# A change to a kernel

A Trainium2 kernel in Tile. Each change is traced through the code before it is run; then its result is given, and at the end why.

## The inputs

From the reference program:

~~~python
D_MODEL = 1024
BATCH = 1
SEQ = 512
DEPTH = 1
N_MEM = 256
GM_GROUPS = 4
GM_DIM = 128
GM_CHUNK = 128
GM_WIDTH = GM_GROUPS * GM_DIM
DN_HEADS = 4
DN_DK = 128
DN_DV = 128
DN_CHUNK = 64
CONV_W = 4
DN_QK = DN_HEADS * DN_DK
DN_V = DN_HEADS * DN_DV
MIX_WIDTH = GM_WIDTH + DN_V
D_FF = 4 * D_MODEL
XA_HEADS = 4
XA_DIM = D_MODEL // XA_HEADS
EPS = 1e-6
IN_SIZES = (GM_WIDTH, GM_WIDTH, DN_QK, DN_QK, DN_V, DN_V, DN_HEADS, DN_HEADS)
D_IN = 2 * GM_WIDTH + 2 * DN_QK + 2 * DN_V + 2 * DN_HEADS
CONV_WIDTH = D_MODEL
CONV_K = 3
HEAD_DIM = 64
N_Q_HEADS = 8
N_KV_HEADS = 2
GQA_GROUP = N_Q_HEADS // N_KV_HEADS
WINDOW = 128
BLOCK = WINDOW
ROPE_THETA = 10000.0
Q_WIDTH = N_Q_HEADS * HEAD_DIM
KV_WIDTH = N_KV_HEADS * HEAD_DIM
D_FF_2 = 2816
FFN_CONV_K = 3
EPS_2 = 1e-5
IN_SIZES_2 = (CONV_WIDTH, CONV_WIDTH, CONV_WIDTH, Q_WIDTH, KV_WIDTH, KV_WIDTH, D_MODEL, D_MODEL)
IN_WIDTH = sum(IN_SIZES_2)
IN_SPLITS = tuple(int(c) for c in np.cumsum(IN_SIZES_2)[:-1])
def setup_inputs(seed=0):
    out = dict(first_inputs(seed))
    for name, value in second_inputs(seed + 1).items():
        if name != "x":
            out[name + "_2"] = value
    return out
def setup_inputs(seed=0):
    import zlib
    import numpy as np
    out = dict(_drawn_inputs(seed))
    spreads = {}
    factors = {'gm_ln_g': 7.479,
     'gm_ln_b': 6.807,
     'gm_bs': 5.257,
     'dn_onorm': 5.26,
     'norm_xa': 8.0,
     'norm_mem': 8.0,
     'norm_mix_w_2': 2.923,
     'b_attn_out_2': 43.984,
     'sinks_2': 51.584,
     'norm_ffn_w_2': 13.571,
     'ffn_conv_b_2': 18.792,
     'norm_final_w_2': 8.255,
     'norm_ffn': 7.991,
     'b_in_2': 3.647}
    for name, (base, spread) in spreads.items():
        noise = np.random.default_rng([zlib.crc32(name.encode()), seed]).standard_normal(out[name].shape)
        drawn = base * np.exp(spread * noise) if base else spread * noise
        out[name] = __import__('jax').numpy.asarray(drawn.astype(out[name].dtype))
    for name, factor in factors.items():
        out[name] = (out[name] * factor).astype(out[name].dtype)
    return out
~~~

## The kernel

This version passes the check below. Parts that the changes do not touch are left out, as marked.

~~~python
from collections import deque
from contextlib import ExitStack
import numpy as np
import concourse.bass as bass
import concourse.tile as tile
from concourse import mybir
F32 = mybir.dt.float32
F32R = mybir.dt.float32r
I32 = mybir.dt.int32
U8 = mybir.dt.uint8
AF = mybir.ActivationFunctionType
ALU = mybir.AluOpType
AX = mybir.AxisListType
P = 128
T = 512
D = 1024
NSLOT = 67
NRAW, NWS = 4, 5
NSR, NQ = 2, 2
SPREAD = [6, 2]
QD = [2, 4]
PF = [3, 1]
SLOW = [1.5, 1.5, 5.0]
LT = 0.25
L2 = [0.5, 0.2, 1.2]
DEF = [2, 4]
LO = 2
RD = 10
# ... lines 29 to 31 left out
NWO = 5
NPLAIN = 2
VD = 4
WIDE1 = 44
ROT = 2
NEG = -1.0e30
def weight_order():
    seq = []
    seven = set()
    def pair(name, n1, n2):
        assert len(seq) % 8 == 0
        seven.add(len(seq) // 8)
        for n, o in ((n1, 0), (n2, 1), (n1, 1), (n2, 0)):
            for k in range(o, 8, 2):
                seq.append((name, k, n))
    def cols(name, ns, ks):
        for n in ns:
            for k in ks:
                seq.append((name, k, n))
    def rows(name, ks, ns):
        for k in ks:
            for n in ns:
                seq.append((name, k, n))
    r8 = range(8)
    for lo in (12, 8, 16):
        cols("w_in", range(lo, lo + 4), r8)
    rows("w_in", r8, range(4, 8))
    cols("w_in", range(0, 4), r8)
    cols("w_in", range(20, 24), r8)
    cols("xa_wk", r8, r8)
    rows("xa_wv", r8, range(4))
    rows("xa_wv", r8, range(4, 8))
    cols("w_out", range(NWO), range(4))
    cols("w_out", range(NWO), range(4, 8))
    cols("w_out", range(NWO, 8), r8)
    cols("xa_wq", r8, r8)
    cols("xa_wo", range(4), range(6))
    cols("xa_wo", range(4), (6, 7))
    cols("xa_wo", range(4, 8), r8)
    for what, i, g in ffn_order():
        if what == 1 and i < NPLAIN:
            cols("ffn_w1", (2 * i, 2 * i + 1), r8)
        elif what == 1:
            pair("ffn_w1", 2 * i, 2 * i + 1)
        else:
            cols("ffn_w2", [i], range(8 * g, 8 * g + 8))
    cols("w_in_2", [28, 29, 24, 25, 26, 27], r8)
    for i in range(8):
        cols("w_in_2", [8 + i, 16 + i, i], r8)
    cols("w_in_2", [30], r8)
    cols("w_conv_out_2", r8, r8)
    cols("w_in_2", range(31, 38), r8)
    for i in range(8):
        cols("w_in_2", [38 + i], r8)
        cols("w_attn_out_2", [i], range(4))
    cols("w_mix_out_2", r8, r8)
    for g, (a, b) in enumerate(GROUPS2):
        for i in range(a + (1 if g else 0), b + (1 if b < 22 else 0)):
            if i in SEVEN2:
                pair("w_ffn_up_2", i, 22 + i)
            else:
                cols("w_ffn_up_2", [i, 22 + i], r8)
        cols("w_ffn_down_2", r8, range(a, b))
    return seq, seven
def ffn_order():
    for i in range(4):
        yield 1, i, 0
    for g in range(4):
        for n in range(8):
            if g < 3 and n % 4 == 0:
                yield 1, 4 * g + 4 + n // 4, g + 1
            yield 2, n, g
        if g < 3:
            yield 1, 4 * g + 6, g + 1
            yield 1, 4 * g + 7, g + 1
SEVEN2 = {5, 6, 8, 9, 11, 12, 14, 15, 17, 18, 20}
GROUPS2 = [(0, 8), (8, 16), (16, 22)]
COLS = [
    ("norm_mix", 8), ("norm_xa", 8), ("norm_mem", 8), ("norm_ffn", 8), ("norm_final", 8),
    ("norm_mix_w_2", 8), ("norm_ffn_w_2", 8), ("norm_final_w_2", 8),
    ("dn_conv", 48), ("conv_mix_w_2", 24), ("ffn_conv_w_2", 66), ("ffn_conv_b_2", 22),
    ("b_in_2", 46), ("b_attn_out_2", 8), ("dn_onorm", 1), ("dn_dt_bias", 4), ("dn_a_log", 4),
    ("sinks_2", 8), ("inv_freq", 1), ("rope_sign", 1), ("blk16", 8),
]
COFF = {}
_o = 0
for _n, _c in COLS:
    COFF[_n] = (_o, _c)
    _o += _c
NCOLS = _o
CONST = ["ident", "ones", "ut", "mlo", "mhi"]
NCONST = len(CONST) * P + 2 * 256
def build(tc, A, out, stage=99):
    nc = tc.nc
    ctx = ExitStack()
    with ctx:
        ctx.enter_context(tc.manual_schedule(engines={mybir.EngineType.SP}))
        _build(ctx, tc, nc, A, out, stage)
def _build(ctx, tc, nc, A, out, stage):
    cp = ctx.enter_context(tc.tile_pool(name="cp", bufs=1))
    wp = ctx.enter_context(tc.tile_pool(name="wp", bufs=1))
    ap_ = ctx.enter_context(tc.tile_pool(name="ap", bufs=1))
    pp = ctx.enter_context(tc.tile_pool(name="pp", bufs=1, space=bass.MemoryType.PSUM))
    dp = ctx.enter_context(tc.tile_pool(name="dp", bufs=1, space=bass.MemoryType.DRAM))
    V, S, G, PE = nc.vector, nc.scalar, nc.gpsimd, nc.tensor
    cnt = [0]
    def nm(s):
        cnt[0] += 1
        return f"{s}_{cnt[0]}"
    def t2(dt=F32, shape=(P, T)):
        return ap_.tile(list(shape), dt, tag="t2", bufs=NSLOT, name=nm("t2"))
    def ch(dt=F32):
        return ap_.tile([P, 4, P], dt, tag="t2", bufs=NSLOT, name=nm("ch"))
    def tmp(shape=(P, T)):
        return ap_.tile(list(shape), F32, tag="t2", bufs=NSLOT, name=nm("tmp"))
    def tiny(n, dt=F32):
        return ap_.tile([P, n], dt, tag="tiny", bufs=40, name=nm("tiny"))
    def tinyc(n):
        return ap_.tile([P, n], F32, tag=nm("tinyc"), bufs=1, name=nm("tinyc"))
    def bank(kind="mm"):
        return pp.tile([P, T], F32, tag=kind, bufs=4, name=nm(kind))
    def bank4():
        return pp.tile([P, 4, P], F32, tag="sm", bufs=4, name=nm("sm"))
    colt = cp.tile([P, NCOLS], F32, name="colt")
    nc.sync.dma_start(out=colt, in_=A["cols"])
    cst = cp.tile([P, NCONST], F32, name="cst")
    cm = {n: cst[:, i * P:(i + 1) * P] for i, n in enumerate(CONST)}
    amask = cst[:, len(CONST) * P:].rearrange("p (a b) -> p a b", a=2)
    invm = cp.tile([P, 1, P], U8, name="invm")
    wab = cp.tile([P, 64], F32, name="wab")
    def load_x():
        r = []
        for k in range(8):
            xt = ap_.tile([P, T], F32, tag="t2", bufs=NSLOT, name=nm("res"))
            nc.sync.dma_start(out=xt, in_=A["xT"][k])
            r.append(xt)
            yield r
    def col(name, i=0, n=1):
        o = COFF[name][0] + i
        return colt[:, o:o + n]
    ident = cm["ident"]
    ones = cm["ones"]
    ones_r = cp.tile([P, P], F32R, name="ones_r")
# ... lines 175 to 178 left out
    def prefetch(u, ahead, split_ahead):
        for v in range(u, min(u + ahead, nu - 1) + 1):
            if v not in wraw:
                r = wp.tile([P, 1024], F32, tag="raw", bufs=NRAW, name=nm("raw"))
# ... lines 183 to 186 left out
        for v in range(u, min(u + split_ahead, nu - 1) + 1):
            if v in seven:
                sevens(v, v > u)
            elif v not in wsp and v - 1 not in seven:
                r = wraw[v]
                hi = wp.tile([P, 1024], F32R, tag="whi", bufs=NWS, name=nm("whi"))
                lo = wp.tile([P, 1024], F32R, tag="wlo", bufs=NWS, name=nm("wlo"))
# ... lines 194 to 206 left out
    def load_raw(u, ahead):
        for v in range(u, min(u + ahead, nu - 1) + 1):
            if v not in wraw:
                r = wp.tile([P, 1024], F32, tag="raw", bufs=NRAW, name=nm("raw"))
                nc.sync.dma_start(out=r, in_=A["wts"][v])
                wraw[v] = r
    sevp = {}
    def sevens(u, later):
        if u not in sevp:
            load_raw(u, 1)
            sevp[u] = seven_steps(u)
        n = SPREAD[0] if later else len(sevp[u][1])
        todo = sevp[u][1]
        for j in range(min(n, len(todo))):
            if later:
                defer(SPREAD[1] * j, lambda todo=todo: todo and todo.pop(0)())
            else:
                todo.pop(0)()
    def seven_steps(u):
        r0, r1 = wraw[u], wraw[u + 1]
        wd = lambda dt, tag, b: wp.tile([P, 1024], dt, tag=tag, bufs=b, name=nm(tag))
# ... lines 228 to 230 left out
        def s75():
            t["s75"] = wd(F32, "sraw", NSR)
            V.tensor_tensor(t["s75"].rearrange("p (a b) -> p a b", a=2), r3,
                            r1[:, T:].unsqueeze(1).to_broadcast([P, 2, T]), op=ALU.add)
        def hi(n, src):
            def f():
                s = src()
                w = s.shape[-1]
                t[n] = (wd(F32R, "whi", NWS), wd(F32R, "wlo", NWS)) if w > T else (t2(F32R), t2(F32R))
                S.copy(t[n][0], s)
            return f
        def lo(n, src):
            def f():
                V.tensor_sub(t[n][1], src(), t[n][0].bitcast(F32))
            return f
        def s6():
            t["s64"] = wd(F32, "sraw", NSR)
            V.tensor_add(t["s64"][:, :T], t["s75"][:, T:], r0[:, :T])
        def s4():
            V.tensor_add(t["s64"][:, T:], t["s64"][:, :T], r1[:, :T])
        def both(*fs):
            def f():
                for g in fs:
                    g()
            return f
        def end():
            h = lambda n, j: tuple(a[:, j * T:(j + 1) * T] for a in t[n])
            op.update({1: h("a", 0), 4: h("a", 1), 7: h("s75s", 0), 5: h("s75s", 1),
                       6: h("s64s", 0), 3: h("s64s", 1), 2: t["b"]})
# ... lines 260 to 269 left out
    SEVEN = [(1, "B11", 0, 0), (5, "V1", 2, 0), (2, "B21", 1, 0), (7, "V7", 2, 1), (3, "B22", 3, 0),
             (6, "V6", 1, 1), (4, "T4", 3, 1)]
    def pairg(name, n1, n2, ops, then, kind="mm"):
        i = wst["i"]
        flush(i)
        u = i // 8
        assert i % 8 == 0 and u in seven and order[i] == (name, 0, n1) and order[i + 4] == (name, 1, n2)
        sevens(u, False)
        lops, left = sevp.pop(u)
        assert not left
        wraw.pop(u - 1, None)
        wsp.pop(u - 1, None)
        wraw.pop(u)
        wraw.pop(u + 1)
        load_raw(u + 2, 3)
        if u + 2 in seven:
            sevens(u + 2, True)
        else:
            defer(7, lambda: prefetch(u + 2, 0, 0))
        bs = [None] * 4
        H = T // 2
        for j, (l, r, b, h) in enumerate(SEVEN):
            if bs[b] is None:
                bs[b] = bank(kind)
            ps = bs[b][:, h * H:(h + 1) * H]
            whi, wlo = lops[l]
            for p in range(4):
                wst["i"] = i + (4 * j + p) * 16 // 28
                flush(wst["i"])
                ks = slice(p * P, (p + 1) * P)
                mm3(ps, whi[:, ks], wlo[:, ks], *ops[p][r], p == 0, p == 3)
                yield 3 * 0.118
            if j == 1:
                c0 = t2()[:, :H]
                S.copy(c0, bs[0][:, :H])
        wst["i"] = i + 16
        q = wp.tile([P, 1024], F32, tag="q", bufs=NQ, name=nm("q"))
        q4 = q.rearrange("p (a b) -> p a b", a=4)
        bc = lambda a: a.unsqueeze(1).to_broadcast([P, 2, H])
        b3 = lambda n: bs[n].rearrange("p (a b) -> p a b", a=2)
        V.tensor_tensor(q4[:, 0:4:3, :], b3(1), bc(c0), op=ALU.add)
        V.tensor_tensor(q4[:, 1:3, :], b3(2), bc(q4[:, 3, :]), op=ALU.add)
        V.tensor_add(q4[:, 3, :], bs[2][:, :H], q4[:, 2, :])
        V.tensor_tensor(q4[:, 1:3, :], b3(3), q4[:, 1:3, :], op=ALU.add)
        then(q)
    def rights(x, gname, xs):
        H = T // 2
        f = lambda hl, j: (hl[0][:, j * H:(j + 1) * H], hl[1][:, j * H:(j + 1) * H])
        res = [{} for _ in range(len(xs) // 2)]
        steps = []
        def one(p):
            st = {}
            def s0():
                st["a"], st["b"] = t2(), t2()
                S.activation(st["a"], x[2 * p], AF.Copy, scale=col(gname, 2 * p))
                S.activation(st["b"], x[2 * p + 1], AF.Copy, scale=col(gname, 2 * p + 1))
            def s1():
                a, b = st["a"], st["b"]
                st["v"], st["w"] = v, w = t2(), t2()
                V.tensor_sub(v[:, H:], b[:, H:], a[:, H:])
                V.scalar_tensor_tensor(out=w[:, :H], in0=a[:, H:], scalar=1.0, in1=a[:, :H],
                                       op0=ALU.mult, op1=ALU.subtract)
                V.tensor_scalar_mul(v[:, :H], w[:, :H], -1.0)
                V.tensor_sub(w[:, :H], w[:, :H], b[:, H:])
                V.scalar_tensor_tensor(out=w[:, H:], in0=w[:, :H], scalar=-1.0, in1=b[:, :H],
                                       op0=ALU.mult, op1=ALU.subtract)
            def s2():
                vs = split(st["v"])
                ws = split(st["w"])
                res[p].update({"B11": f(xs[2 * p], 0), "B21": f(xs[2 * p + 1], 0), "B22": f(xs[2 * p + 1], 1),
                               "V1": f(vs, 0), "V7": f(vs, 1), "V6": f(ws, 0), "T4": f(ws, 1)})
            return [s0, s1, s2]
        for p in range(len(xs) // 2):
            steps.extend(one(p))
        return res, steps
    late = []
    def defer(n, fn):
        late.append((wst["i"] + n, fn))
        late.sort(key=lambda e: e[0])
    def flush(i=1 << 30):
        while late and late[0][0] <= i:
            late.pop(0)[1]()
# ... lines 352 to 367 left out
    def mm3(ps, ahi, alo, bhi, blo, start, stop):
        PE.matmul(ps, lhsT=ahi, rhs=bhi, start=start, stop=False)
        PE.matmul(ps, lhsT=ahi, rhs=blo, start=False, stop=False)
        PE.matmul(ps, lhsT=alo, rhs=bhi, start=False, stop=stop)
    def ling(name, n, ks, mv, ps, start=True, stop=True, off=0):
        ks = list(ks)
        for k in ks:
            whi, wlo = nxt(name, k, n)
            hi, lo = mv[k - off]
            mm3(ps, whi, wlo, hi, lo, start and k == ks[0], stop and k == ks[-1])
            yield 3 * 0.216 * ps.shape[-1] / T
    def lin(name, n, ks, mv, ps=None, start=True, stop=True, off=0):
        if ps is None:
            ps = bank()
        for _ in ling(name, n, ks, mv, ps, start, stop, off):
            pass
        return ps
    bg = deque()
    def fill(us):
        t = 0.0
        while bg and t < us:
            try:
                d = next(bg[0])
            except StopIteration:
                bg.popleft()
                continue
            if d is None:
                break
            t += d
        return t
    def seq(*gens):
        for g in gens:
            yield from g
    def drive(gens, slow=1.0):
        now = 0.0
        live = [[0.0, g] for g in gens]
        while live:
            for e in live:
                if e[0] <= now:
# ... lines 407 to 410 left out
                    except StopIteration:
                        live.remove(e)
                    break
            else:
                t = fill(0.1)
                now = now + t if t else min(e[0] for e in live)
    def split(src, g=None, shape=(P, T)):
        hi, lo = t2(F32R, shape), t2(F32R, shape)
        split_to(hi, lo, src, g)
        return hi, lo
    def split_to(hi, lo, src, g=None):
        if g is None:
            S.copy(hi, src)
            V.tensor_sub(lo, src, hi.bitcast(F32))
        else:
            S.activation(hi, src, AF.Copy, scale=g)
            V.scalar_tensor_tensor(out=lo, in0=src, scalar=g, in1=hi.bitcast(F32),
                                   op0=ALU.mult, op1=ALU.subtract)
    def zpad():
        zp = ap_.tile([P, T + 4], F32, tag="t2", bufs=NSLOT, name=nm("zp"))
        G.memset(zp[:, 0:4], 0.0)
        return zp
    def rsqrt_g(r, a, lat=0.3):
        t, h = (tiny(a.shape[-1]), tiny(a.shape[-1])) if a.shape[-1] < 64 else (tmp(a.shape), tmp(a.shape))
        al = 0.375 ** 0.5
        V.tensor_scalar(r.bitcast(I32), a.bitcast(I32), -0.5, float(0x5F3759DF),
                        op0=ALU.mult, op1=ALU.add)
        yield 0.0, lat
        V.tensor_mul(t, r, r)
        yield 0.0, lat
        V.scalar_tensor_tensor(out=h, in0=t, scalar=al, in1=a, op0=ALU.mult, op1=ALU.mult)
        yield 0.0, lat
        V.scalar_tensor_tensor(out=t, in0=h, scalar=-1.25 / al, in1=h, op0=ALU.add, op1=ALU.mult)
        yield 0.0, lat
        V.scalar_tensor_tensor(out=r, in0=t, scalar=1.875, in1=r, op0=ALU.add, op1=ALU.mult)
        yield 0.0, lat
        V.tensor_mul(t, r, r)
        yield 0.0, lat
        V.scalar_tensor_tensor(out=t, in0=t, scalar=-0.5, in1=a, op0=ALU.mult, op1=ALU.mult)
        yield 0.0, lat
        V.scalar_tensor_tensor(out=r, in0=t, scalar=1.5, in1=r, op0=ALU.add, op1=ALU.mult)
    def rsqrt_tiny(r, a):
        for _ in rsqrt_g(r, a):
            pass
    def square_acc(acc, src, first, g=None, eng=G):
        dst = acc if first else tmp()
        w = src.shape[-1]
        if g is None:
            S.activation(dst[:, :w], src, AF.Square)
        else:
            S.activation(dst[:, :w], src, AF.Square, scale=g)
        if not first:
            eng.tensor_add(acc[:, :w], acc[:, :w], dst[:, :w])
    def colsum(acc, nt):
        ps = bank4()
        for i in range(nt):
            PE.matmul(ps[:, i, :], lhsT=acc[:, i * P:(i + 1) * P], rhs=ones, start=True, stop=True)
        return ps[:, :nt, 0:1].rearrange("p a b -> p (a b)")
    def row_bc(c, nt, dst=None):
        ps = bank("sm")
        for i in range(nt):
            PE.matmul(ps[:, i * P:(i + 1) * P], lhsT=c[:, i:i + 1].to_broadcast([P, P]),
                      rhs=ident, start=True, stop=True)
        r = dst if dst is not None else ap_.tile([P, T], F32, tag="t2", bufs=NSLOT, name=nm("rbc"))
        S.copy(r[:, :nt * P], ps[:, :nt * P])
        return r
    def rstd_cols(acc, nt, eps):
        s = colsum(acc, nt)
        a = tiny(nt)
        V.tensor_scalar(a, s, 1.0 / D, eps, op0=ALU.mult, op1=ALU.add)
        r = tinyc(nt)
        rsqrt_tiny(r, a)
        return r
    def norm_later(acc, eps, r, at):
        def cols():
            a = tiny(4)
            V.tensor_scalar(a, colsum(acc, 4), 1.0 / D, eps, op0=ALU.mult, op1=ALU.add)
            rsqrt_tiny(r, a)
        defer(at, cols)
    def wide_later(acc, eps, rbt, at, square):
        def part():
            hi, lo = split(acc)
            ps = bank("sm")
            PE.matmul(ps, lhsT=ones_r, rhs=hi, start=True, stop=False)
            PE.matmul(ps, lhsT=ones_r, rhs=lo, start=False, stop=True)
            if square:
                V.tensor_scalar(rbt, ps, 1.0 / D, eps, op0=ALU.mult, op1=ALU.add)
                V.reciprocal(rbt, rbt)
                return
            a = tmp()
            V.tensor_scalar(a, ps, 1.0 / D, eps, op0=ALU.mult, op1=ALU.add)
            step(rsqrt_g(rbt, a))
        def step(g):
            if next(g, None) is not None:
                defer(1, lambda: step(g))
        defer(at, part)
    def acc_tile():
        return ap_.tile([P, T], F32, tag="t2", bufs=NSLOT, name=nm("acc"))
    xs = []
    warm = tinyc(1)
    G.memset(warm, 0.0)
    S.copy(warm, warm)
    acc = acc_tile()
    for k, x in enumerate(load_x()):
        if k == 1:
            prefetch(0, 0, 0)
        if k == X1:
            prefetch(0, 1, 0)
# ... lines 519 to 521 left out
    for k in range(8):
        square_acc(acc, x[k], k == 0, eng=V)
    rc = rstd_cols(acc, 4, 1e-6)
    rb = row_bc(rc, 4)
    nc.sync.dma_start(out=wab, in_=A["wab"])
    def conv4(ps, j, lst):
        zp = zpad()
        V.tensor_mul(zp[:, 4:], ps, rb)
        c = tmp()
        S.activation(c, zp[:, 1:1 + T], AF.Copy, scale=col("dn_conv", 4 * j))
        def rest():
            for i in (1, 2, 3):
                V.scalar_tensor_tensor(out=c, in0=zp[:, 1 + i:1 + i + T], scalar=col("dn_conv", 4 * j + i),
                                       in1=c, op0=ALU.mult, op1=ALU.add)
            defer(DEF[1], last)
        def last():
            o = t2()
            S.activation(o, c, AF.Silu)
            lst.append(o)
        defer(DEF[0], rest)
    kf, qf, vf, gv, gu, gate, ys = [], [], [], [], [], [], []
    def conv_g(lst, n0, j0):
        for h in range(4):
            ps = bank()
            yield from ling("w_in", n0 + h, range(8), xs, ps)
            conv4(ps, j0 + h, lst)
    for _ in conv_g(kf, 12, 4):
# ... lines 549 to 552 left out
    for i in range(4):
        g = ap_.tile([P, T], F32, tag="t2", bufs=NSLOT, name=nm("gm"))
# ... lines 555 to 557 left out
    wabs = cp.tile([P, 8, 16], F32R, name="wabs")
# ... lines 559 to 562 left out
    def v16(t):
        return t.rearrange("p (c e) -> p c e", c=4)
    beta, g16, dec = tinyc(16), tinyc(16), tinyc(32)
    edec, ekd, cd = tinyc(16), tinyc(16), tinyc(16)
    MM, TR = 4 * 0.218, 4 * 0.109
    def decay():
        psab = bank("sm")
        for k in range(8):
            for i in range(2):
                PE.matmul(psab[:16, :], lhsT=wabs[:, k, :], rhs=xs[k][i], start=k == 0 and i == 0,
                          stop=k == 7 and i == 1)
        ab = tmp()
        V.memset(ab, 0.0)
        V.tensor_mul(ab[:16, :], psab[:16, :], rb[:16, :])
        yield 3.4, 1.0
        psT = bank4()
# ... lines 579 to 590 left out
        V.scalar_tensor_tensor(out=b16, in0=a16, scalar=-1.0, in1=a16, op0=ALU.mult, op1=ALU.max)
# ... lines 592 to 612 left out
        V.scalar_tensor_tensor(out=ser, in0=ser, scalar=2.0, in1=b16, op0=ALU.mult, op1=ALU.mult)
        yield 0.0, LT
        V.scalar_tensor_tensor(out=ser, in0=a16, scalar=0.0, in1=ser, op0=ALU.max, op1=ALU.add)
        yield 0.0, LT
        V.tensor_tensor(v16(g16), v16(ser), aneg.unsqueeze(1).to_broadcast([P, 4, 4]), op=ALU.mult)
# ... lines 618 to 632 left out
    dinv = dp.tile([P, 256], F32, name="dinv")
    G.memset(inv, 0.0)
    G.memset(inv[:, 0:256:17], 1.0)
    def prep(c):
# ... lines 637 to 642 left out
        E, ET = ch(), ch()
# ... lines 644 to 665 left out
        V.scalar_tensor_tensor(out=nb, in0=r2, scalar=-1.0, in1=beta[:, c4], op0=ALU.mult, op1=ALU.mult)
        yield 0.0, LT
        V.tensor_mul(nbe, nb, edec[:, c4])
        ps = bank4()
        for h in range(4):
            PE.matmul(ps[:, h, :], lhsT=kf[h][:, cs], rhs=kf[h][:, cs], start=True, stop=True)
        N = E
# ... lines 673 to 675 left out
        dn = dp.tile([4 * 16512], F32, name=nm("dn"))
# ... lines 677 to 684 left out
    def inv16():
        b3 = blk.rearrange("p (i j) -> p i j", i=16)
        x3 = inv.rearrange("p (i j) -> p i j", i=16)
        yield 0.0, 4.0
        for i in range(1, 16):
            pr = tmp((P, 256))[:, :i * i].rearrange("p (a b) -> p a b", a=i)
            V.tensor_tensor(pr, x3[:, 0:i, 0:i], b3[:, i:i + 1, 0:i].to_broadcast([P, i, i]), op=ALU.mult)
            yield 0.0, LT
            V.tensor_reduce(x3[:, 0:i, i:i + 1], pr, axis=AX.X, op=ALU.add)
            yield 0.0, LT
        nc.sync.dma_start(out=dinv, in_=inv)
# ... lines 696 to 719 left out
    def prep2(c):
# ... lines 721 to 733 left out
        ps = bank4()
        for h in range(4):
            PE.matmul(ps[:, h, :], lhsT=N[:, h, :], rhs=U[:, h, :], start=True, stop=True)
        Y = ch()
        S.copy(Y, ps)
        yield MM, 0.9
        ps = bank4()
# ... lines 741 to 745 left out
        for w in (32, 64):
# ... lines 747 to 752 left out
            Y = ch()
# ... lines 754 to 852 left out
        ps = bank4()
# ... lines 854 to 860 left out
    def posts():
        for c in range(4):
            while len(post) <= c:
                yield 0.0, 0.5
            yield from post[c]
    def preps():
        yield from decay()
        while len(kf) < 4:
            yield 0.0, 0.5
        for c in (0, 2):
            yield from both([prep(c), prep(c + 1)])
        yield from inv16()
        for c in (0, 2):
            yield from both([prep2(c), prep2(c + 1)])
    def both(live):
        now = 0.0
        live = [[0.0, g] for g in live]
# ... lines 878 to 909 left out
        def stats(t):
            st = tiny(24)
            for j in range(4):
                V.bn_stats(st[:, 6 * j:6 * j + 6], g4[t][:, j * P:(j + 1) * P])
            for j in range(4):
                V.bn_aggr(mv[:, 8 * t + 2 * j:8 * t + 2 * j + 2], st[:, 6 * j:6 * j + 6])
        def norms():
            for t in range(4):
                for j in range(4):
                    js, e = slice(j * P, (j + 1) * P), slice(4 * t + j, 4 * t + j + 1)
                    S.activation(g4[t][:, js], g4[t][:, js], AF.Identity, scale=rs[:, e], bias=nr[:, e])
                G.tensor_mul(g4[t], g4[t], gmc[0])
                G.tensor_add(g4[t], g4[t], gmc[1])
                gv.append(g4[t])
        def root():
            m2 = mv.rearrange("p (g e) -> p g e", e=2)
            V.tensor_scalar_add(va, m2[:, :, 1:2].rearrange("p a b -> p (a b)"), 1e-6)
            rsqrt_tiny(rs, va)
            V.scalar_tensor_tensor(out=nr, in0=m2[:, :, 0:1].rearrange("p a b -> p (a b)"), scalar=-1.0,
                                   in1=rs, op0=ALU.mult, op1=ALU.mult)
            defer(2, norms)
# ... lines 931 to 933 left out
    def act_g(lst, n0, func):
        for j in range(4):
            ps = bank()
            yield from ling("w_in", n0 + j, range(8), xs, ps)
            t = tmp()
            V.tensor_mul(t, ps, rb)
            g = t2()
            S.activation(g, t, func)
            lst.append(g)
# ... lines 943 to 968 left out
        def part(i):
            hi, lo = t2(F32R), t2(F32R)
            for j in range(2):
                js = slice(j * 256, j * 256 + 256)
                split_to(hi[:, js], lo[:, js], mts[i][:, js], col("norm_mem", 2 * i + j))
                memp.append((hi[:, js], lo[:, js]))
                square_acc(accm, mts[i][:, js], i == 0 and j == 0)
        def root():
            rcm = rstd_cols(accm, 2, 1e-6)
            defer(6, lambda: memc.extend((rcm, row_bc(rcm, 2))))
# ... lines 979 to 1007 left out
    def wout_g():
        for n in range(NWO):
            ps = bank("mm" if n < 4 else "sm")
            yield from ling("w_out", n, range(4), ys, ps, stop=False)
            wo1.append(ps)
# ... lines 1013 to 1020 left out
    acc = acc_tile()
    pss = [lin("w_out", n, range(4, 8), ys, ps=wo1[n], start=False) for n in range(NWO)]
    xs2 = []
    for n in range(8):
        ps = pss[n] if n < NWO else lin("w_out", n, range(8), ys)
# ... lines 1026 to 1036 left out
    def q_g():
        for n in range(8):
            ps = bank()
            yield from ling("xa_wq", n, range(8), xs, ps)
            qq.append(split(ps))
    def head(h):
# ... lines 1043 to 1047 left out
        for tp in range(2):
            ps = bank("sm")
            p3 = ps.rearrange("p (a b) -> p a b", a=2)
            for a in range(2):
                ts = slice((2 * tp + a) * P, (2 * tp + a + 1) * P)
                for j in range(2):
                    mm3(p3[:, a, :], qs[j][0][:, ts], qs[j][1][:, ts], KT[2 * h + j][0], KT[2 * h + j][1],
                        j == 0, j == 1)
            mx = tiny(2)
# ... lines 1057 to 1060 left out
            pr = t2().rearrange("p (a b) -> p a b", a=2)
            sm = tiny(2)
            for a in range(2):
                S.activation(pr[:, a, :], p3[:, a, :], AF.Exp, scale=rs16[:, 2 * tp + a:2 * tp + a + 1],
                             bias=mx[:, a:a + 1], accum_out=sm[:, a:a + 1])
            yield 0.0, L2[2]
            V.reciprocal(sm, sm)
            yield 0.0, L2[1]
            for a in range(2):
                V.tensor_scalar_mul(pr[:, a, :], pr[:, a, :], sm[:, a:a + 1])
            pm.append(pr)
        yield 0.0, 1.0
        pT = []
        for m in range(2):
            ps = bank("sm")
            for t in range(4):
                PE.transpose(ps[:, t * P:(t + 1) * P], pm[t // 2][:, t % 2, m * P:(m + 1) * P], ident)
# ... lines 1078 to 1080 left out
        for j in range(2):
            ps = bank("sm")
            vs = slice((h % 2) * 256 + j * P, (h % 2) * 256 + (j + 1) * P)
            for m in range(2):
# ... lines 1085 to 1089 left out
    def wo_g():
        while len(os_) < 6:
            yield None
        for n in range(4):
            ps = bank()
            yield from ling("xa_wo", n, range(6), os_, ps, stop=False)
            wo1.append(ps)
    bg.append(q_g())
    bg.append(wo_g())
    drive([seq(head(0), head(2)), seq(head(1), head(3))], SLOW[1])
    fill(1e9)
    pss = [lin("xa_wo", n, (6, 7), os_, ps=wo1[n], start=False) for n in range(4)]
    acc = acc_tile()
    xs2 = []
    for n in range(8):
        ps = pss[n] if n < 4 else lin("xa_wo", n, range(8), os_)
        V.tensor_add(x[n], x[n], ps)
        xs2.append(split(x[n], col("norm_ffn", n)))
        square_acc(acc, x[n], n == 0, eng=V if n == 7 else G)
    if stage == 2:
        return dump(nc, x, out)
    xs = xs2
    rb2 = acc_tile()
    wide_later(acc, 1e-6, rb2, WIDE1, True)
    rops, steps = rights(x, "norm_ffn", xs)
    for j, f in enumerate(steps):
        defer(1 + VD * (j // 3) + j % 3, f)
    cosT, sinT = acc_tile(), acc_tile()
    def rotary():
        ang, kk = tmp(), tmp()
        posi = ap_.tile([P, T], I32, tag="t2", bufs=NSLOT, name="posi")
        S.dma_start(out=posi, in_=A["pos"])
        yield
        V.tensor_copy(ang, posi)
        V.tensor_scalar_mul(ang, ang, col("inv_freq"))
        yield
        MAGIC = 12582912.0
        V.tensor_scalar(kk, ang, float(1.0 / (2 * np.pi)), MAGIC, op0=ALU.mult, op1=ALU.add)
        V.tensor_scalar_add(kk, kk, -MAGIC)
        yield
        c1 = 6.28125
        c2 = float(np.float32(np.round((2 * np.pi - c1) * 2.0 ** 20) / 2.0 ** 20))
        c3 = float(np.float32(2 * np.pi - c1 - c2))
        for cc in (c1, c2, c3):
            V.scalar_tensor_tensor(out=ang, in0=kk, scalar=-cc, in1=ang, op0=ALU.mult, op1=ALU.add)
            yield
        lim = float(np.nextafter(np.float32(np.pi), np.float32(0)))
        V.tensor_scalar(ang, ang, lim, -lim, op0=ALU.min, op1=ALU.max)
        S.activation(sinT, ang, AF.Sin)
        yield
        V.scalar_tensor_tensor(out=ang, in0=ang, scalar=-1.0, in1=ang, op0=ALU.mult, op1=ALU.max)
        V.tensor_scalar(ang, ang, -1.0, float(np.pi / 2), op0=ALU.mult, op1=ALU.add)
        yield
        S.activation(cosT, ang, AF.Sin)
        V.tensor_scalar_mul(sinT, sinT, col("rope_sign"))
    def turn_on(g):
        if next(g, 0) != 0:
            defer(ROT, lambda: turn_on(g))
    def hidden(i, kind):
        def then(q, neg=True):
            hs[2 * i] = [t2(F32R), t2(F32R)]
            hs[2 * i + 1] = [t2(F32R), t2(F32R)]
            def relu():
                if neg:
                    for j in range(2):
                        S.activation(q[:, j * T:(j + 1) * T], q[:, j * T:(j + 1) * T], AF.Relu, scale=1.0 - 2 * j)
                S.activation(q, q, AF.Square)
                for j in range(2):
                    S.copy(hs[2 * i + j][0], q[:, j * T:(j + 1) * T])
            def low():
                for j in range(2):
                    hi, lo = hs[2 * i + j]
                    V.tensor_sub(lo, q[:, j * T:(j + 1) * T], hi.bitcast(F32))
            defer(QD[0], relu)
            defer(QD[1], low)
        if i < NPLAIN:
            q = wp.tile([P, 1024], F32, tag="q", bufs=NQ, name=nm("q"))
            for j in range(2):
                S.activation(q[:, j * T:(j + 1) * T], lin("ffn_w1", 2 * i + j, range(8), xs), AF.Relu)
            then(q, False)
            return
        for _ in pairg("ffn_w1", 2 * i, 2 * i + 1, rops, then, kind):
            pass
    hs = {}
    acc = acc_tile()
    acc2 = acc_tile()
    xs2 = []
    gf2 = tinyc(8)
    V.tensor_mul(gf2, col("norm_final", 0, 8), col("norm_mix_w_2", 0, 8))
    for what, n, g in ffn_order():
        if what == 1:
            hidden(n, "sm" if n % 2 else "mm")
            continue
        if g == 1 and n == 0:
            turn_on(rotary())
        ps = lin("ffn_w2", n, range(8 * g, 8 * g + 8), hs)
        t = tmp()
        V.tensor_mul(t, ps, rb2)
        if g < 3:
            G.tensor_add(x[n], x[n], t)
        else:
            V.tensor_add(x[n], x[n], t)
            xs2.append(split(x[n], gf2[:, n:n + 1]))
            square_acc(acc, x[n], n == 0, eng=V if n == 7 else G)
            square_acc(acc2, x[n], n == 0, col("norm_final", n), eng=V if n == 7 else G)
        if n == 7:
            for k in range(8 * g, 8 * g + 8):
                hs.pop(k)
    xs = xs2
    rc12, rc, rb, rb1 = tinyc(8), tinyc(4), acc_tile(), acc_tile()
    def norm12():
        a, m = tiny(8), tiny(4)
        V.tensor_scalar(a[:, 0:4], colsum(acc, 4), 1.0 / D, 1e-6, op0=ALU.mult, op1=ALU.add)
        s2 = colsum(acc2, 4)
        V.reciprocal(m, a[:, 0:4])
        V.scalar_tensor_tensor(out=m, in0=m, scalar=1.0 / D, in1=s2, op0=ALU.mult, op1=ALU.mult)
        V.tensor_scalar_add(a[:, 4:8], m, 1e-5)
        rsqrt_tiny(rc12, a)
        V.tensor_mul(rc, rc12[:, 0:4], rc12[:, 4:8])
        defer(3, lambda: row_bc(rc, 4, dst=rb))
        defer(5, lambda: row_bc(rc12, 4, dst=rb1))
    defer(N12, norm12)
    def norm_x(n):
        V.scalar_tensor_tensor(out=x[n], in0=x[n], scalar=col("norm_final", n), in1=rb1,
                               op0=ALU.mult, op1=ALU.mult)
# ... lines 1215 to 1219 left out
    def proj_g(n):
        ps = bank()
        yield from ling("w_in_2", n, range(8), xs, ps)
        t = tmp()
        V.tensor_mul(t, ps, rb)
        return t
    def biased(n):
        g = proj_g(n)
        while True:
            try:
                next(g)
            except StopIteration as e:
                return e.value
    def rope(n, t, then):
        S.activation(t, t, AF.Identity, bias=col("b_in_2", n))
        sw = tmp()
        for a, b in ((0, 32), (32, 0), (64, 96), (96, 64)):
            nc.sync.dma_start(out=sw[a:a + 32, :], in_=t[b:b + 32, :])
        def turn():
            V.tensor_mul(t, t, cosT)
            V.tensor_mul(sw, sw, sinT)
            V.tensor_add(t, t, sw)
            defer(1, lambda: then(t))
        defer(RD, turn)
    kz, vz = [], []
    at = [None] * 4
    qq = []
    def ksplit(kt):
        for j in range(2):
            hi, lo = t2(F32R), t2(F32R)
            G.memset(hi[64 - 64 * j:128 - 64 * j, :].bitcast(F32), 0.0)
            G.memset(lo[64 - 64 * j:128 - 64 * j, :].bitcast(F32), 0.0)
            r = slice(64 * j, 64 * j + 64)
            S.copy(hi[r, :], kt[r, :])
            V.tensor_sub(lo[r, :], kt[r, :], hi[r, :].bitcast(F32))
            kz.append((hi, lo))
    def vsplit(vt):
        ps = bank4()
# ... lines 1258 to 1268 left out
    def kvq_g():
        t = yield from proj_g(28)
        rope(28, t, ksplit)
        t = yield from proj_g(29)
        S.activation(t, t, AF.Identity, bias=col("b_in_2", 29))
        defer(2, lambda t=t: vsplit(t))
        for i in range(4):
            t = yield from proj_g(24 + i)
            rope(24 + i, t, lambda t: qq.append(split(t)))
# ... lines 1278 to 1342 left out
        ps = bank("sm")
# ... lines 1344 to 1353 left out
        at[i] = split(ps)
    def conv3(zp, wname, j):
        c = tmp()
        S.activation(c, zp[:, 2:2 + T], AF.Copy, scale=col(wname, 3 * j))
        for i in (1, 2):
            V.scalar_tensor_tensor(out=c, in0=zp[:, 2 + i:2 + i + T], scalar=col(wname, 3 * j + i),
                                   in1=c, op0=ALU.mult, op1=ALU.add)
        return c
    cs_ = []
    def conv2_g():
        for i in range(8):
# ... lines 1365 to 1368 left out
            V.scalar_tensor_tensor(out=zp[:, 4:], in0=cx, scalar=col("b_in_2", 16 + i), in1=ccx,
                                   op0=ALU.add, op1=ALU.mult)
            c = tmp()
            S.activation(c, zp[:, 2:2 + T], AF.Copy, scale=col("conv_mix_w_2", 3 * i))
            def taps(zp=zp, c=c, i=i):
                for j in (1, 2):
                    V.scalar_tensor_tensor(out=c, in0=zp[:, 2 + j:2 + j + T], scalar=col("conv_mix_w_2", 3 * i + j),
                                           in1=c, op0=ALU.mult, op1=ALU.add)
# ... lines 1377 to 1380 left out
            S.copy(hi, c)
            defer(1, lambda c=c, hi=hi, lo=lo: V.tensor_sub(lo, c, hi.bitcast(F32)))
            cs_.append((hi, lo))
    yc = []
    def gated_g():
        sg0 = None
        for n in range(-1, 8):
            if n == -1:
                t = yield from proj_g(30)
                sg0 = t2()
                S.activation(sg0, t, AF.Sigmoid, bias=col("b_in_2", 30))
                continue
            ps = bank()
            yield from ling("w_conv_out_2", n, range(8), cs_, ps)
# ... lines 1395 to 1413 left out
    for i in range(8):
        t = biased(38 + i)
        g = tmp()
        S.activation(g, t, AF.Sigmoid, bias=col("b_in_2", 38 + i))
        ps = lin("w_attn_out_2", i, range(4), at)
        V.scalar_tensor_tensor(out=g, in0=ps, scalar=col("b_attn_out_2", i), in1=g, op0=ALU.add, op1=ALU.mult)
        V.tensor_add(yc[i], yc[i], g)
        ms.append(split(yc[i]))
    acc = acc_tile()
    xs2 = []
    for n in range(8):
        ps = lin("w_mix_out_2", n, range(8), ms)
        V.tensor_add(x[n], x[n], ps)
        xs2.append(split(x[n], col("norm_ffn_w_2", n)))
        square_acc(acc, x[n], n == 0, eng=V if n == 7 else G)
    if stage == 4:
        return dump(nc, x, out)
    xs = xs2
    rb = acc_tile()
    wide_later(acc, 1e-5, rb, 8, False)
    rops2, steps = rights(x, "norm_ffn_w_2", xs)
    for j, f in enumerate(steps):
        defer(10 + 14 * (j // 3) + 2 * (j % 3), f)
    def hidden7(i):
        hl = (t2(F32R), t2(F32R))
        def then(q):
            zp = zpad()
            V.tensor_mul(zp[:, 4:], q[:, :T], rb)
            st = {}
            def taps():
                st["c"] = conv3(zp, "ffn_conv_w_2", i)
            def gate():
                c = st["c"]
                S.activation(c, c, AF.Silu, bias=col("ffn_conv_b_2", i))
                defer(1, lambda: V.scalar_tensor_tensor(out=c, in0=q[:, T:], scalar=-1.0, in1=c,
                                                        op0=ALU.mult, op1=ALU.mult))
                defer(2, lambda: S.copy(hl[0], c))
                defer(4, lambda: V.tensor_sub(hl[1], c, hl[0].bitcast(F32)))
            defer(1, taps)
            defer(2, gate)
        for _ in pairg("w_ffn_up_2", i, 22 + i, rops2, then, "sm" if i % 3 == 2 else "mm"):
            pass
        return hl
    def hidden2(i):
        if i in SEVEN2:
            return hidden7(i)
        ps = lin("w_ffn_up_2", i, range(8), xs)
        psg = lin("w_ffn_up_2", 22 + i, range(8), xs)
        zp = zpad()
        V.tensor_mul(zp[:, 4:], ps, rb)
        c = conv3(zp, "ffn_conv_w_2", i)
        S.activation(c, c, AF.Silu, bias=col("ffn_conv_b_2", i))
        V.tensor_mul(c, c, psg)
        return split(c)
    hs = []
    for g, (a, b) in enumerate(GROUPS2):
        hs += [hidden2(i) for i in range(a + (1 if g else 0), b)]
        if g == 2:
            break
        nx = [hidden2(b)] if b < 22 else []
        for n in range(8):
            ps = lin("w_ffn_down_2", n, range(a, b), hs, off=a)
            t = tmp()
            V.tensor_mul(t, ps, rb)
            G.tensor_add(x[n], x[n], t)
        hs = nx
    a, b = GROUPS2[2]
    nk = b - a
    held = []
    flush()
    u0 = wst["i"] // 8
    assert wst["i"] % 8 == 0
    def hold(n):
        while len(held) < min(n, 2 * (nu - u0)):
            u = u0 + len(held) // 2
            if u in wsp:
                hi, lo = wsp[u]
                held.extend((hi[:, j * T:(j + 1) * T], lo[:, j * T:(j + 1) * T]) for j in range(2))
                continue
            for v in range(u, min(u + 3, nu)):
                if v not in wraw:
                    r = wp.tile([P, 1024], F32, tag="raw", bufs=NRAW, name=nm("raw"))
# ... lines 1496 to 1498 left out
            for j in range(2):
                held.append(split(r[:, j * T:(j + 1) * T]))
            wraw.pop(u)
    H = T // 2
    PAIRS = [(0, 1), (3, 4), (2, 5), (6, 7)]
    for hf in range(2):
        ts = slice(hf * H, (hf + 1) * H)
        acc = acc_tile()
        pss = [None] * 8
        ss = bank("sm")[:, :H]
        st = {}
        for p in PAIRS:
# ... lines 1511 to 1513 left out
        def part(n, ks):
            if pss[n] is None:
                pss[n] = bank()
            for k in ks:
                i = n * nk + k
                hold(i // 4 + 4)
                hi, lo = held[i // 4]
                ws = slice((i % 4) * P, (i % 4 + 1) * P)
                mm3(pss[n][:, :H], hi[:, ws], lo[:, ws], hs[k][0][:, ts], hs[k][1][:, ts], k == 0, k == nk - 1)
        if hf == 0:
            for n in range(3):
                part(n, range(nk - 1))
        for n in range(8):
            part(n, range(nk - 1, nk) if hf == 0 and n < 3 else range(nk))
            xn = x[n][:, ts]
            t = tmp()
            V.tensor_mul(t[:, :H], pss[n][:, :H], rb[:, ts])
            V.tensor_add(xn, xn, t[:, :H])
            if n < 7:
                square_acc(acc, xn, n == 0, eng=V)
            else:
                PE.matmul(ss, lhsT=ones, rhs=acc[:, :H], start=True, stop=False)
                square_acc(acc2, xn, True)
                PE.matmul(ss, lhsT=ones, rhs=acc2[:, :H], start=False, stop=True)
            S.activation(st[n][0], xn, AF.Copy, scale=col("norm_final_w_2", n))
            if n == 0:
                acc2 = acc_tile()
        a_, s_ = tmp((P, H)), tmp((P, H))
        V.tensor_scalar(a_, ss, 1.0 / D, 1e-5, op0=ALU.mult, op1=ALU.add)
        for _ in rsqrt_g(s_, a_):
            pass
        for p in PAIRS:
            for n in p:
                (G if n in (2, 5) else V).tensor_mul(st[n][0], st[n][0], s_)
                if p[0] == 6:
                    nc.sync.dma_start(out=out[n][:, ts], in_=st[n][0])
            if p[0] < 6:
                nc.sync.dma_start(out=out[p[0]:p[1] + 1:p[1] - p[0], :, ts].rearrange("a p t -> p a t"), in_=st[p[0]][1])
def dump(nc, x, out):
    for n in range(8):
        nc.sync.dma_start(out=out[n], in_=x[n])
def layout(inputs):
    f = {k: np.asarray(v) for k, v in inputs.items()}
    W = {n: f[n][0] for n in ("w_in", "w_out", "xa_wq", "xa_wk", "xa_wv", "xa_wo", "ffn_w1", "ffn_w2",
                              "w_in_2", "w_conv_out_2", "w_attn_out_2", "w_mix_out_2", "w_ffn_up_2",
                              "w_ffn_down_2")}
    hp = np.concatenate([np.arange(64) + 64 * h for i in range(4) for h in (i, 4 + i)])
    pc = np.arange(5888)
# ... lines 1562 to 1564 left out
    order, _ = weight_order()
    assert len(order) % 8 == 0
    wts = np.empty((len(order) // 8, P, 8, P), np.float32)
    for i, (n, k, c) in enumerate(order):
        wts[i // 8, :, i % 8, :] = W[n][k * P:(k + 1) * P, c * P:(c + 1) * P]
    wts = wts.reshape(-1, P, 1024)
    def cols(v):
        return np.ascontiguousarray(v.reshape(-1, P).T)
    def rep(v):
        return np.broadcast_to(v.reshape(1, -1), (P, v.size))
    def taps(v, nt):
        return v.reshape(nt, -1, P).transpose(2, 1, 0).reshape(P, -1)
# ... lines 1577 to 1588 left out
    c["inv_freq"] = np.tile(inv, 4).reshape(P, 1)
    c["rope_sign"] = np.tile(np.repeat(np.float32([-1, 1]), 32), 2).reshape(P, 1)
# ... lines 1591 to 1616 left out
def kernel(**inputs):
# ... lines 1618 to 1621 left out
    A = {n: nc.dram_tensor(n, a.shape, mybir.dt.from_np(a.dtype), kind="ExternalInput").ap()
         for n, a in arrays.items()}
    out = nc.dram_tensor("yT", (8, P, T), F32, kind="ExternalOutput").ap()
# ... lines 1625 to 1630 left out
~~~

## The check

Each version is built for the chip and then run in the instruction-level simulator with its race detector on. The run must end, and the outputs must be finite and agree with the reference within bounds. A version can fail by a data race, a semaphore race, a deadlock, NaN or inf, wrong values, a read of memory that it has not written, or a refusal by the build. The simulator fills memory that was never written with NaN and refuses most reads of bytes that still belong to an earlier tile. Tile gives a tile its slot at its first write; tiles of one tag take their slots in the order in which the code first writes them, while other ready work may be reordered; a deadlock over slots is found when the kernel is built.

## Change 1, to the kernel above

~~~diff
--- before.py
+++ after.py
@@ -85,13 +85,14 @@
         cols("w_in_2", [38 + i], r8)
         cols("w_attn_out_2", [i], range(4))
     cols("w_mix_out_2", r8, r8)
-    for g, (a, b) in enumerate(GROUPS2):
-        for i in range(a + (1 if g else 0), b + (1 if b < 22 else 0)):
-            if i in SEVEN2:
-                pair("w_ffn_up_2", i, 22 + i)
-            else:
-                cols("w_ffn_up_2", [i, 22 + i], r8)
-        cols("w_ffn_down_2", r8, range(a, b))
+    for what, i, g in ffn2_order():
+        if what == 2:
+            cols("w_ffn_down_2", [i], range(*GROUPS2[g]))
+        elif i in SEVEN2:
+            pair("w_ffn_up_2", i, 22 + i)
+        else:
+            cols("w_ffn_up_2", [i, 22 + i], r8)
+    cols("w_ffn_down_2", r8, range(*GROUPS2[2]))
     return seq, seven
 def ffn_order():
     for i in range(4):
@@ -104,7 +105,15 @@
         if g < 3:
             yield 1, 4 * g + 6, g + 1
             yield 1, 4 * g + 7, g + 1
-SEVEN2 = {5, 6, 8, 9, 11, 12, 14, 15, 17, 18, 20}
+def ffn2_order():
+    for i in range(8):
+        yield 1, i, 0
+    for g, pairs in ((0, [8, 9, 10, 11, 12, 13, 14, 15]), (1, [16, 17, 18, None, 19, 20, 21, None])):
+        for n in range(8):
+            if pairs[n] is not None:
+                yield 1, pairs[n], g + 1
+            yield 2, n, g
+SEVEN2 = {4, 6, 8, 9, 11, 12, 14, 15, 17, 18, 20}
 GROUPS2 = [(0, 8), (8, 16), (16, 22)]
 COLS = [
     ("norm_mix", 8), ("norm_xa", 8), ("norm_mem", 8), ("norm_ffn", 8), ("norm_final", 8),
@@ -487,22 +496,24 @@
             V.tensor_scalar(a, colsum(acc, 4), 1.0 / D, eps, op0=ALU.mult, op1=ALU.add)
             rsqrt_tiny(r, a)
         defer(at, cols)
-    def wide_later(acc, eps, rbt, at, square):
+    def wide_later(acc, eps, rbt, at, square, a=None, then=None):
         def part():
             hi, lo = split(acc)
             ps = bank("sm")
             PE.matmul(ps, lhsT=ones_r, rhs=hi, start=True, stop=False)
             PE.matmul(ps, lhsT=ones_r, rhs=lo, start=False, stop=True)
             if square:
-                V.tensor_scalar(rbt, ps, 1.0 / D, eps, op0=ALU.mult, op1=ALU.add)
-                V.reciprocal(rbt, rbt)
+                V.tensor_scalar(a, ps, 1.0 / D, eps, op0=ALU.mult, op1=ALU.add)
+                then()
+                V.reciprocal(rbt, a)
                 return
-            a = tmp()
             V.tensor_scalar(a, ps, 1.0 / D, eps, op0=ALU.mult, op1=ALU.add)
             step(rsqrt_g(rbt, a))
         def step(g):
             if next(g, None) is not None:
                 defer(1, lambda: step(g))
+            elif then is not None:
+                then()
         defer(at, part)
     def acc_tile():
         return ap_.tile([P, T], F32, tag="t2", bufs=NSLOT, name=nm("acc"))
@@ -1109,8 +1120,11 @@
     if stage == 2:
         return dump(nc, x, out)
     xs = xs2
-    rb2 = acc_tile()
-    wide_later(acc, 1e-6, rb2, WIDE1, True)
+    rb2, ms2 = acc_tile(), acc_tile()
+    def scale_up():
+        for j in range(8):
+            defer(1 + j, lambda j=j: V.tensor_mul(x[j], x[j], ms2))
+    wide_later(acc, 1e-6, rb2, WIDE1, True, ms2, scale_up)
     rops, steps = rights(x, "norm_ffn", xs)
     for j, f in enumerate(steps):
         defer(1 + VD * (j // 3) + j % 3, f)
@@ -1183,12 +1197,9 @@
         if g == 1 and n == 0:
             turn_on(rotary())
         ps = lin("ffn_w2", n, range(8 * g, 8 * g + 8), hs)
-        t = tmp()
-        V.tensor_mul(t, ps, rb2)
-        if g < 3:
-            G.tensor_add(x[n], x[n], t)
-        else:
-            V.tensor_add(x[n], x[n], t)
+        V.tensor_add(x[n], x[n], ps)
+        if g == 3:
+            V.tensor_mul(x[n], x[n], rb2)
             xs2.append(split(x[n], gf2[:, n:n + 1]))
             square_acc(acc, x[n], n == 0, eng=V if n == 7 else G)
             square_acc(acc2, x[n], n == 0, col("norm_final", n), eng=V if n == 7 else G)
@@ -1430,10 +1441,15 @@
         return dump(nc, x, out)
     xs = xs2
     rb = acc_tile()
-    wide_later(acc, 1e-5, rb, 8, False)
+    sc = acc_tile()
+    def scale_up2():
+        V.tensor_mul(sc, sc, rb)
+        for j in range(8):
+            defer(44 + 2 * j, lambda j=j: V.tensor_mul(x[j], x[j], sc))
+    wide_later(acc, 1e-5, rb, 8, False, sc, scale_up2)
     rops2, steps = rights(x, "norm_ffn_w_2", xs)
     for j, f in enumerate(steps):
-        defer(10 + 14 * (j // 3) + 2 * (j % 3), f)
+        defer(8 + 10 * (j // 3) + 2 * (j % 3), f)
     def hidden7(i):
         hl = (t2(F32R), t2(F32R))
         def then(q):
@@ -1451,7 +1467,7 @@
                 defer(4, lambda: V.tensor_sub(hl[1], c, hl[0].bitcast(F32)))
             defer(1, taps)
             defer(2, gate)
-        for _ in pairg("w_ffn_up_2", i, 22 + i, rops2, then, "sm" if i % 3 == 2 else "mm"):
+        for _ in pairg("w_ffn_up_2", i, 22 + i, rops2, then, "sm" if i % 3 != 0 else "mm"):
             pass
         return hl
     def hidden2(i):
@@ -1465,20 +1481,20 @@
         S.activation(c, c, AF.Silu, bias=col("ffn_conv_b_2", i))
         V.tensor_mul(c, c, psg)
         return split(c)
-    hs = []
-    for g, (a, b) in enumerate(GROUPS2):
-        hs += [hidden2(i) for i in range(a + (1 if g else 0), b)]
-        if g == 2:
-            break
-        nx = [hidden2(b)] if b < 22 else []
-        for n in range(8):
-            ps = lin("w_ffn_down_2", n, range(a, b), hs, off=a)
-            t = tmp()
-            V.tensor_mul(t, ps, rb)
-            G.tensor_add(x[n], x[n], t)
-        hs = nx
+    hs = {}
+    for what, n, g in ffn2_order():
+        if what == 1:
+            hs[n] = hidden2(n)
+            continue
+        a, b = GROUPS2[g]
+        ps = lin("w_ffn_down_2", n, range(a, b), hs)
+        V.tensor_add(x[n], x[n], ps)
+        if n == 7:
+            for k in range(a, b):
+                hs.pop(k)
     a, b = GROUPS2[2]
     nk = b - a
+    hs = [hs[a + k] for k in range(nk)]
     held = []
     flush()
     u0 = wst["i"] // 8
@@ -1526,9 +1542,8 @@
         for n in range(8):
             part(n, range(nk - 1, nk) if hf == 0 and n < 3 else range(nk))
             xn = x[n][:, ts]
-            t = tmp()
-            V.tensor_mul(t[:, :H], pss[n][:, :H], rb[:, ts])
-            V.tensor_add(xn, xn, t[:, :H])
+            V.tensor_add(xn, xn, pss[n][:, :H])
+            V.tensor_mul(xn, xn, rb[:, ts])
             if n < 7:
                 square_acc(acc, xn, n == 0, eng=V)
             else:
~~~

### Trace

1. Hunks in order.
 - `weight_order`: the layer-2 FFN weights now follow `ffn2_order()`, one `w_ffn_down_2` column (8 blocks) per step.
 - New `ffn2_order`; `SEVEN2` has 4 in place of 5.
 - `wide_later` takes `a` and `then`; its `tmp()` goes.
 - Layer 1: new tile `ms2` (tag `t2`), `scale_up` multiplies `x[j]` in place; `rb2` is applied to `x[n]` only at `g == 3`, and `t` goes.
 - Layer 2: new `sc` (tag `t2`), `scale_up2`, denser `rights` schedule.
 - `hidden7`: bank tag is `"sm"` for `i % 3 != 0`.
 - Main loop: `hs` becomes a dict, walked by `ffn2_order`; groups are popped at `n == 7`.
 - Tail: add, then multiply by `rb`.

2. Weight order. Does emission match consumption? Hidden units are 16 blocks, down columns for groups 0 and 1 are 8, and the last group is 8 × 6 = 48. Every `pair` therefore starts on a multiple of 8, and `assert len(seq) % 8 == 0` holds. The consumer iterates the same generator. `None` entries only skip a hidden step. Group 1 yields 16, 17, 18, 19, 20, 21, which is all of group 2. After the loop, `hs = [hs[a + k] for k in range(nk)]` takes 16..21, present under those names. Closed.

3. Algebra, layer 1. With m = mean + eps, `ms2` = m and `rb2` = 1/m. The old sum was x + Σps/m; the new one is (x·m + Σps)·(1/m), which is equal. Who writes `ms2` first? `V.tensor_scalar(a, ps, ...)` with `a = ms2` comes before `then()`, which only defers. `V.reciprocal(rbt, a)` then writes `rb2`. Does the scaling land between the readers of x and the first add? `rights` s0 reads x at offsets 1, 5, 9, 13. `part` is at 44, the multiplies at about 45 to 52. Hidden 0..3 take 64 blocks and hidden 4 takes 16 more before the first `ffn2` add. The order is right, and Tile adds the waits.

4. Algebra, layer 2. `rsqrt_g` has seven yields, so `step` runs at 8, 9, ..., 15 and the eighth `next` returns None, calling `then`. `scale_up2` makes `sc` = a·rsqrt(a), the square root. The x multiplies come at 15 + 44 + 2j, that is 59 to 73. `rights` s0 is at 8, 18, 28, 38, and s2 ends at 8 + 30 + 4 = 42. The first paired hidden, i = 4, starts at block 64. The first down add is after 8 × 16 + 16 = 144 blocks. The values agree, including the final `V.tensor_mul(xn, xn, rb[:, ts])`.

5. Operands. `V.tensor_add(x[n], x[n], ps)` has one PSUM input. The Trainium skill (PSUM page) allows VectorE at most one tensor input from PSUM, so this form is legal. The in-place operands coincide exactly, not partially. Closed.

6. Weight slots. After a pair at u, a down unit u+2 and a pair at u+3 follow. A pair holds three full `whi`/`wlo` tiles (`a`, `s75s`, `s64s`), and the half-width `b` goes to `(t2(F32R), t2(F32R))`. With 3 + 1 + 3 against `NWS` = 5, the later tiles wait for the first pair's matmuls, which come earlier. This ring can advance provided the pair's matmuls can run.

7. The `t2` ring, `NSLOT` = 67, under the new interleaving. Standing through the layer-2 FFN:
 - `x`: 8 tiles (`load_x` uses tag `t2`).
 - `xs`: 8 splits × 2 = 16, needed by plain hidden 10, 13, 16, 19, 21.
 - `rights`: `vs` and `ws` splits, 4 tiles for each of 4 pairs = 16, needed until i = 20.
 - `rb`: 1, needed in the tail.
 Total 41. Group 0's `hs[0..7]` adds 8 × 2 = 16, giving 57. `sc` is dead by about block 73.

8. Who frees group 0? Each `lin("w_ffn_down_2", n, range(0, 8), hs)` reads all eight, so none is released before the matmuls of n = 7. Before that, the generator yields hidden 8 with n = 0, 9 with n = 1, ..., 15 with n = 7. By hand:
 - after hidden 8: 59;
 - after hidden 10: 63;
 - after hidden 12: 67, full, with no room for `zp`, `c`, `c0` or `b`;
 - after hidden 13: 69;
 - hidden 15: 73.
 The earlier loop built only one hidden ahead (`nx = [hidden2(b)]`), a peak of 59 plus temporaries.

9. Does the count contradict the passing layer 1? There 41 + 16 + 8 (two hidden steps ahead, four tiles each) = 65, and `cosT`, `sinT` make 67. A `t` for a down column would be the 68th. It need not be written for PE to finish the remaining columns: those need `hs`, `whi`/`wlo` and up to four `mm` banks, so group 1 can still be freed. The question for layer 2 is whether PE can likewise run ahead to n = 7.

10. Follow that escape. Tiles of one tag are first written in code order. Hidden 13 is plain: `zpad()`, `conv3`'s `c`, then `split(c)`, needing slots 68 and 69 for results alone. The `b` pair of hidden 14 (in `SEVEN2`) is also `t2` and stands behind those writes, or competes with the same results if its deferred steps come slightly sooner; its `c0` also comes after. Without `b`, the `B21` product of pair 14 cannot be multiplied, so part of its weight tiles stay held. The n = 7 column's weights lie behind the units of 14 and 15 in the `raw` ring (4) and the `whi`/`wlo` rings (5), all filled in order. Pair 14 takes three of five, and pair 15 wants three more before down 7. The cycle is: hidden 13's output waits for group 0's slots; group 0 waits for down 7; down 7's `mm` bank is first written after those of pair 15 (`15 % 3` is 0); pair 15's `B21` bank waits for its `b`, a `t2` tile.

11. Could anything standing be released early? `xs` and the `rights` splits are read again by group 2; x and `rb` by the tail; hidden 8..12 by group 1's columns, after down 7. Hidden 8..15 cannot share slots with group 0. Reordering ready work does not create six slots.

12. Remaining place: bank tags. `"sm"` for `i % 3 != 0` takes four banks per pair from `bufs=4`; their DVE readers are emitted at the pair's end. By itself this only serialises.

13. Weighing. The arithmetic, order and operand rules come out sound. The slot demand is 73 standing tiles against 67, with the release placed after the demand, on every schedule. Omitted lines (`nxt`, `prefetch`, part of `seven_steps`) could shift when weights are fetched, but not the ring sizes. The forecast is a slot deadlock, expected when the kernel is built.

Verdict before the run: it deadlocks (chance of passing: 10 in 100).

### Result

The version deadlocked.

~~~text
DeadlockException: Deadlock detected!
Tile t2_2209_11850 (needed by I-11994, InstTensorTensor from kernel.py::1467) is waiting for a slot of tag 't2' of pool 'ap' (bufs=67); all of that tag's slots are held by acc_1953_10414, res_587_2832, res_588_2834, res_589_2836, res_590_2838, res_591_2840, res_592_2842, res_593_2844, res_594_2846, t2_1902_10136, t2_1903_10137, t2_1908_10173, t2_1909_10174, t2_1915_10212, t2_1916_10213, t2_1922_10251, t2_1923_10252, t2_1929_10290, t2_1930_10291, t2_1936_10329, t2_1937_10330, t2_1943_10368, t2_1944_10369, t2_1950_10407, t2_1951_10408, t2_1972_10491, t2_1973_10492, t2_1974_10495, t2_1975_10496,  [cut]
Tile whi_2293_12402 (needed by I-12404, InstTensorCopy from kernel.py::210) is waiting for a slot of tag 'whi' of pool 'wp' (bufs=5); all of that tag's slots are held by whi_2237_12044, whi_2242_12071, whi_2268_12242, whi_2274_12275, whi_2287_12343.
Tile raw_2282_12297 (needed by I-12298, InstDMACopy from kernel.py::220) is waiting for a slot of tag 'raw' of pool 'wp' (bufs=4); all of that tag's slots are held by raw_2233_12034, raw_2255_12130, raw_2280_12293, raw_2281_12295.
If the tiles on a line above must be live at the same time, raise bufs= for their tag or give some of them another tag.
  line 1640, in kernel: with tile.TileContext(nc) as tc:
~~~

## Trying a fix

Steps 7 to 10 found this fault. Tile `t2_2209_11850` is `hl[1]` at line 1467 and finds all 67 `t2` slots held; `whi` (5) and `raw` (4) wait too. `ffn2_order` must emit fewer hidden units before column 7, which no larger weight ring would supply.

~~~diff
--- before.py
+++ after.py
@@ -109,9 +109,11 @@
     for i in range(8):
         yield 1, i, 0
-    for g, pairs in ((0, [8, 9, 10, 11, 12, 13, 14, 15]), (1, [16, 17, 18, None, 19, 20, 21, None])):
+    for g in range(2):
         for n in range(8):
-            if pairs[n] is not None:
-                yield 1, pairs[n], g + 1
+            if n % 4 == 0:
+                yield 1, 8 * g + 8 + n // 4, g + 1
             yield 2, n, g
+        for i in range(8 * g + 10, min(8 * g + 16, 22)):
+            yield 1, i, g + 1
 SEVEN2 = {4, 6, 8, 9, 11, 12, 14, 15, 17, 18, 20}
 GROUPS2 = [(0, 8), (8, 16), (16, 22)]
~~~

Only two units now precede column 7: 57 standing tiles plus 4 results, and at most `b` (2), `c0`, `zp` and `c`, make 66 of 67. The weights follow the same generator, with pairs still aligned and 16 to 21 complete for the tail. The margin of one slot is thin, deferred temporaries could overlap more, and the rescaled residual sums have not yet been run. Layer 1's similar spacing favours a pass. Chance of passing: 82 in 100.

The patched version passed the check.

The run confirms that the new order builds and passes, though not on a chip; it did not test the 66-slot peak alone, and that count rests in part on left-out lines that set when each `b` pair is made. The patch cures the fault for the check, giving up the interleaving of hidden 10 to 15 and 18 to 21 with the down columns, which they now follow. "Only two units now precede column 7" is false: ten do, two beyond group 0. Raising `NSLOT` is another place, not tried here, and it needs SBUF taken from the other pools.

## Why change 1 failed

The rule: a slot returns only after its tile's last use, and tiles of one tag are first written in code order, so the release must not lie behind a demand for more slots than the tag has. Before the change, `nx = [hidden2(b)]` kept this: one unit was built ahead of the group's columns, and the others came after the column that frees the group.

On a chip. The build stops while the instructions are being ordered, so no program exists and nothing reaches a chip.

The trace in hindsight. Step 8 decided it: 57 standing tiles, eight units ahead, release only after column 7, against 67.

Step 10 puts the first block too late, at "hidden 13's output waits for group 0's slots". The stalled write is `hl[1]` in `hidden7`, and 13 is not in `SEVEN2`, so it takes `split(c)` instead. Likely the blocked unit is 12: step 8's "after hidden 12: 67" leaves out that `c` is live while `hl[1]` is written, so that unit already asks for 68.

Steps 6 and 10 lean on partly left-out `prefetch` and `seven_steps`. The first result left the arithmetic of steps 3 and 4 untested; the patched version keeps those lines and passed.

To carry over. When producer units are interleaved with columns that each read a whole group, count the tag's other tiles that still have readers, the group, every unit emitted before the last column, and the temporary that the last write itself reads, against the tag's `bufs`. Then check whether that column's weights can still arrive through their own rings.
